# A change to a kernel

A Trainium2 kernel in raw Bass. Each change is traced through the code before it is run; then its result is given, and at the end why.

## The inputs

From the reference program:

~~~python
D_MODEL = 1024
BATCH = 1
SEQ = 256
DEPTH = 1
D_MIX = D_MODEL
D_CONV = D_MIX // 2
CONV_GROUPS = 8
D_GLA = D_MIX - D_CONV
GLA_HEADS = 4
HEAD_V = D_GLA // GLA_HEADS
HEAD_K = HEAD_V // 2
D_GLA_K = GLA_HEADS * HEAD_K
GATE_RANK = 16
GATE_NORMALIZER = 16.0
CHUNK = 64
D_FF = 2816
CONV_WIDTH = 3
EPS = 1e-6
SPLIT_SIZES = (D_CONV, D_CONV, D_CONV,
               D_GLA_K, D_GLA_K, D_GLA, D_GLA,
               GATE_RANK, GATE_RANK)
D_IN = sum(SPLIT_SIZES)
QBLK = 128
P_DIM = 256
MLA_HEADS = 8
Q_LORA = 256
KV_LORA = 128
NOPE_D = 64
ROPE_D = 32
V_D = 64
ROPE_THETA = 10000.0
ML_HEADS = 4
ML_HD = 128
ML_W = ML_HEADS * ML_HD
CONV_K = 4
MIX_W = MLA_HEADS * V_D + ML_W
IN_W = Q_LORA + KV_LORA + ROPE_D + ML_W + ML_W + ML_HEADS + ML_HEADS
N_GROUPS = 4
EXPERTS_PER_GROUP = 8
N_EXPERTS = N_GROUPS * EXPERTS_PER_GROUP
TOP_K = 2
D_EXPERT = 256
MOE_BLK = 128
_drawn_inputs = setup_inputs
def setup_inputs(seed=0):
    out = dict(first_inputs(seed))
    for name, value in second_inputs(seed + 1).items():
        if name != "x":
            out[name + "_2"] = value
    return out
def setup_inputs(seed=0):
    import zlib
    import numpy as np
    out = dict(_drawn_inputs(seed))
    spreads = {}
    factors = {'gate_bias_fwd': 2.871,
     'gate_bias_bwd': 2.804,
     'q_norm_g_2': 8.0,
     'kv_norm_g_2': 7.984,
     'conv_b_2': 3.882,
     'b_igate_2': 64.0,
     'mh_norm_g_2': 13.791,
     'ml_skip_2': 24.863,
     'b_router_group_2': 64.0,
     'b_router_expert_2': 42.057,
     'norm_ple_g_2': 64.0,
     'norm_ffn_g_2': 6.189}
    for name, (base, spread) in spreads.items():
        noise = np.random.default_rng([zlib.crc32(name.encode()), seed]).standard_normal(out[name].shape)
        drawn = base * np.exp(spread * noise) if base else spread * noise
        out[name] = jnp.asarray(drawn.astype(out[name].dtype))
    for name, factor in factors.items():
        out[name] = (out[name] * factor).astype(out[name].dtype)
    return out
~~~

## The kernel

This version passes the check below. Parts that the changes do not touch are left out, as marked.

~~~python
from contextlib import ExitStack
import numpy as np
import concourse.bass as bass
from concourse import mybir
F32 = mybir.dt.float32
F32R = mybir.dt.float32r
BF16 = mybir.dt.bfloat16
I32 = mybir.dt.int32
ALU = mybir.AluOpType
ACT = mybir.ActivationFunctionType
AX = mybir.AxisListType.X
P = 128
SEQ = 256
TB = SEQ // P
D = 1024
KD = D // P
# ... lines 17 to 19 left out
CH = 64
# ... lines 21 to 30 left out
A_SCALE = 1.0 / float(np.sqrt(NOPE + ROPE))
THETA = 10000.0
# ... lines 33 to 42 stand in the diff
def build(nc, a, out):
    with ExitStack() as ctx:
# ... lines 45 to 68 left out
        for group, steps in STEPS.items():
            base = 0
# ... lines 71 to 75 left out
        def sig(name):
            name = shared[name][0] if name in shared else name
            if name not in sems:
                sems[name] = ctx.enter_context(nc.semaphore(name))
            return sems[name]
        def sb(name, shape, dt=F32):
            return ctx.enter_context(nc.sbuf_tensor(name, shape, dt))
        ps = ctx.enter_context(nc.psum_tensor("ps", [P, 8, 512], F32))
        x_tok = sb("x_tok", [P, TB, D])
        hn = sb("hn", [P, TB, D])
        hT = sb("hT", [P, KD, SEQ])
        W_at = nc.sbuf_base
        W = sb("W", [P, SLOTS * UNIT])
        junk = sb("junk", [P, D])
        gbc = sb("gbc", [P, D])
        ident = sb("ident", [P, P])
        ones = sb("ones", [P, P])
# ... lines 93 to 95 left out
        prow = sb("prow", [P, P])
        par = sb("par", [P, P])
# ... lines 98 to 104 stand in the diff
            return [nc.alloc_sbuf_tensor_at(f"{name}_{part}", [P, n], F32R, offset=base + 4 * (word + k * n)).ap()
                    for k, part in enumerate(("high", "low"))]
        def slot(n):
            s = (n % SLOTS) * UNIT
            return W[:, s:s + UNIT]
# ... lines 110 to 114 left out
        off = [0]
        def take(n):
            o = off[0]
            off[0] += n
            assert off[0] <= NAR, off
            return arena[:, o:o + n]
        def v3(t, a_):
            return t.rearrange("p (a b) -> p a b", a=a_)
# ... lines 123 to 153 left out
        off[0] = 0
# ... lines 155 to 161 left out
        off[0] = 4224
# ... lines 163 to 167 left out
        brt = take(36)
        bif = take(2)
# ... lines 170 to 176 stand in the diff
        ptok = v3(take(512), 2)
        off[0] += -(arena_at // 4 + off[0]) % 8
        KEEP = off[0]
        w_up_hl = [v4(t, 4, KD) for t in split_pair("w_up", arena_at, KEEP, 4096)]
        uact_hl = [v4(t, 2, 2) for t in split_pair("uact", arena_at, KEEP + 8192, 1024)]
        hT_hl = [v3(t, KD) for t in split_pair("hT", W_at, 0, 2048)]
        w_dn_hl = [v3(t, 2) for t in split_pair("w_down", W_at, UNIT, 2048)]
        assert KEEP + 8192 + 2048 <= NAR
# ... lines 185 to 201 left out
        off[0] = 0
# ... lines 203 to 215 left out
        mmv = v3(small[:, 18:34], 8)
        mstd = small[:, 34:42]
# ... lines 218 to 245 stand in the diff
        w_in = a["w_in"][0].rearrange("(k p) n -> p k n", p=P)
        w_out = a["w_out"][0].rearrange("(k p) n -> p k n", p=P)
# ... lines 248 to 254 left out
        w_pg = a["w_ple_gate_2"][0].rearrange("(k p) n -> p k n", p=P)
        wA = W[:, 5 * UNIT:6 * UNIT][:, 0:KD * 416].rearrange("p (k n) -> p k n", k=KD)
        PAN = [W[:, s * UNIT:(s + 1) * UNIT].rearrange("p (k n) -> p k n", k=KD) for s in range(SLOTS)]
# ... lines 258 to 270 stand in the diff
        DN = [W[:, 4 * UNIT + s * 2048:4 * UNIT + (s + 1) * 2048].rearrange("p (i n) -> p i n", i=2) for s in (0, 1)]
        KV_AT = (((3, 0), (1, 0), (3, 256)), ((0, 0), (4, 0), (0, 256)))
# ... lines 273 to 276 left out
        def _(sp):
# ... lines 278 to 280 left out
            for n, (src, width) in enumerate(dense):
                if n == 1:
                    sp.wait_ge(sig("frow_landed"), 16)
                if n >= SLOTS:
                    sp.wait_ge(sig("panel_used"), n - SLOTS + 1)
                sp.dma_start(panel(n, width), src).then_inc(sig(f"landed{n % SLOTS}"), 16)
# ... lines 287 to 290 left out
            def load_up(i, s):
                for g in range(2):
                    sp.dma_start(U[s][:, :, g, :],
                                 w_up[:, :, bass.ds(i * 256 + g * D_FF, 256)]).then_inc(sig(f"up_landed{s}"), 16)
            def load_down(i, s):
                sp.dma_start(DN[s], w_down[:, bass.ds(i * 2, 2), :]).then_inc(sig(f"down_landed{s}"), 16)
# ... lines 297 to 323 left out
            sp.dma_start(PAN[0], w_in2[:, :, C2_XM:C2_XM + 512]).then_inc(sig("xm_landed"), 16)
            sp.dma_start(PAN[1], w_in2[:, :, C2_Z:C2_Z + 512]).then_inc(sig("zw_landed"), 16)
# ... lines 326 to 328 left out
            sp.dma_start(wm[:, 1], a["w_mk_2"][0].rearrange("h d e -> d h e")).then_inc(sig("wm_landed"), 16)
            sp.dma_start(wm[:, 2], a["w_mv_2"][0].rearrange("h d e -> d h e")).then_inc(sig("wm_landed"), 16)
# ... lines 331 to 375 stand in the diff
            sp.wait_ge(sig("stored"), 32)
        @block.gpsimd
        def _(pool):
            pool.memset(ident[:], 0.0).then_inc(sig("cleared"), 1)
            pool.memset(ones[:], 1.0).then_inc(sig("cleared"), 1)
# ... lines 381 to 387 left out
            pool.affine_select(out=ident[:], in_=ident[:], compare_op=ALU.not_equal, fill=1.0, base=0,
                               pattern=[[-1, P]], channel_multiplier=1).then_inc(sig("ident_ready"), 1)
            pool.memset(rmask.rearrange("p (c t) -> p c t", t=CH)[:, :, 0:1], 0.0).then_inc(sig("rmask_ready"), 1)
            pool.affine_select(out=mask2[:, 0, :], in_=mask2[:, 0, :], compare_op=ALU.is_ge, fill=0.0, base=0,
                               pattern=[[1, P]], channel_multiplier=-1).then_inc(sig("mask_cut"), 1)
            pool.affine_select(out=mask2[:, 1, :], in_=mask2[:, 1, :], compare_op=ALU.is_ge, fill=0.0, base=0,
                               pattern=[[-1, P]], channel_multiplier=1).then_inc(sig("mask_cut"), 1)
            pool.wait_ge(sig("mask_cut"), 2)
            pool.affine_select(out=mask2[:, :, 0:CH], in_=mask2[:, :, 0:CH], compare_op=ALU.is_ge, fill=0.0,
                               base=CH - 1, pattern=[[0, 2], [0, CH]], channel_multiplier=-1).then_inc(sig("mask_cut"), 1)
            pool.affine_select(out=mask2[:, :, CH:P], in_=mask2[:, :, CH:P], compare_op=ALU.is_ge, fill=0.0,
                               base=-CH, pattern=[[0, 2], [0, CH]], channel_multiplier=1).then_inc(sig("mask_cut"), 1)
# ... lines 400 to 405 left out
            for i in range(ROPE // 2):
                inv = float(np.float32(1.0) / np.float32(np.float32(THETA) ** (np.float32(2 * i) / np.float32(ROPE))))
# ... lines 408 to 414 stand in the diff
                               pattern=[[-1, 4], [0, P]], channel_multiplier=1).then_inc(sig("const2"), 1)
            pool.wait_ge(sig("const2"), 1)
            pool.affine_select(out=cmask[:, 0:P], in_=cmask[:, 0:P], compare_op=ALU.is_ge, fill=NEG, base=0,
                               pattern=[[1, P]], channel_multiplier=-1).then_inc(sig("const2"), 1)
            pool.wait_ge(sig("const2"), 2)
            pool.affine_select(out=ustrict, in_=ustrict, compare_op=ALU.is_gt, fill=0.0, base=0,
                               pattern=[[1, P]], channel_multiplier=-1).then_inc(sig("const2"), 1)
# ... lines 422 to 444 left out
        def _(act):
            def link(ins, count=[0]):
                count[0] += 1
                ins.then_inc(sig("act_chain"), 1)
                act.wait_ge(sig("act_chain"), count[0])
            act.dma_start(prow[0:NROW, :], a["rows"]).then_inc(sig("rows_landed"), 16)
            act.dma_start(frow3, a["conv_ffn"][0].rearrange("t (r c) -> r t c", c=P)).then_inc(sig("frow_landed"), 16)
            act.dma_start(gbc[:], a["norm_mix_post"][0:1, :].broadcast_to([P, D])).then_inc(sig("gbc_landed"), 16)
# ... lines 453 to 474 left out
            act.copy(lr[0:RANK], ps[0:RANK, 2, :].rearrange("p (d t) -> p d t", d=2)).then_inc(sig("lr_ready"), 1)
# ... lines 476 to 570 left out
            for h in range(2):
                act.wait_ge(sig("xm_done"), at("xm_done", h + 1))
                act.copy(xmT[:, 2 * h:2 * h + 2, 3:259], v3(ps[:, 6 + h, :], 2)).then_inc(sig("xm_ready"), 1)
            for h in range(2):
                act.wait_ge(sig("z2_done"), at("z2_done", h + 1))
                act.activation(szT[:, 2 * h:2 * h + 2, :], v3(ps[:, 2 + h, :], 2), ACT.Silu).then_inc(sig("sz_ready"), 1)
            for h in range(M_HEADS):
                act.wait_ge(sig("conv2_done"), at("conv2_done", h + 1))
                act.activation(xcT[:, h, :], xcT[:, h, :], ACT.Silu, bias=par_c("conv_b_2", h)).then_inc(sig("xc_ready"), 1)
            for hp in range(4):
                act.wait_ge(sig("qa_done"), at("qa_done", hp + 1))
                act.copy(qTa[0:64, 2 * hp:2 * hp + 2, :], v3(ps[0:64, 2 * (hp % 2), :], 2)).then_inc(sig("qn_ready"), 1)
            for hp in range(4):
                act.wait_ge(sig("ka_done"), at("ka_done", hp + 1))
                act.copy(kTa[0:64, 2 * hp:2 * hp + 2, :], v3(ps[0:64, 4 + hp, :], 2)).then_inc(sig("kn_ready"), 1)
            for b in range(TB):
                act.wait_ge(sig("v2_done"), at("v2_done", b + 1))
                act.copy(v2[:, b, :], ps[:, b, :]).then_inc(sig("v2_ready"), 1)
            act.wait_ge(sig("ucol_ready"), at("ucol_ready", 1))
            act.activation(ufl, ufl, ACT.Exp, scale=-1.0).then_inc(sig("floor_ready"), 1)
            for h in range(2):
                act.wait_ge(sig("mq_done"), at("mq_done", h + 1))
                act.copy(mqT[:, 2 * h:2 * h + 2, :], v3(ps[:, 6 + h, :], 2)).then_inc(sig("mq_ready"), 1)
            for h in range(2):
                act.wait_ge(sig("mk_done"), at("mk_done", h + 1))
                act.mul(mkT[:, 2 * h:2 * h + 2, :], v3(ps[:, h, :], 2), float(P) ** -0.5).then_inc(sig("mk_ready"), 1)
            for b in range(TB):
                act.wait_ge(sig("mv_done"), at("mv_done", b + 1))
                act.copy(vext[:, b, :, 0:128], v3(ps[:, 3 - b, :], 4)).then_inc(sig("mv_ready"), 1)
# ... lines 600 to 602 left out
            for i in range(2 * 4 + 2):
# ... lines 604 to 611 left out
                if 1 <= i <= 8:
# ... lines 613 to 616 left out
                    act.copy(PTs[(i - 1) % 2][:, 0:n, :], v3(ps[:, 2 + (i - 1) % 2, 0:n * P], n)).then_inc(sig("PTs_ready"), 1)
                if i >= 2 and i % 2 == 1:
                    hp = (i - 2) // 2
                    act.wait_ge(sig("pv_done"), i - 1)
                    act.copy(hT[:, hp, :], ps[:, 4 + hp % 2, 0:256]).then_inc(sig("at_ready"), 1)
            for h in range(M_HEADS):
                act.activation(xcT[:, h, :], xcT[:, h, :], ACT.Copy, scale=par_c("ml_skip_2", h)).then_inc(sig("skip_ready"), 1)
# ... lines 624 to 627 left out
            act.activation(g4[1], g4[1], ACT.Exp).then_inc(sig("rt_exp"), 1)
# ... lines 629 to 660 stand in the diff
                    act.wait_ge(sig("pg_done"), 2 * b + half + 1)
                    act.activation(sgate[:, b, 512 * half:512 * half + 512], ps[:, 4 + 2 * b + half, :],
# ... lines 663 to 665 left out
        def _(dve):
            def link(ins, count=[0]):
                count[0] += 1
                ins.then_inc(sig("dve_chain"), 1)
                dve.wait_ge(sig("dve_chain"), count[0])
# ... lines 671 to 690 left out
            def post_norm(r):
                dve.wait_ge(sig("gbc_landed"), 16 * (r + 1))
                for b in range(TB):
# ... lines 694 to 698 left out
                    dve.tensor_tensor(x_tok[:, b, :], x_tok[:, b, :], hn[:, b, :], ALU.add).then_inc(sig("x_ready"), 1)
            norm(0, "norm_mix_pre")
            for d, name in enumerate(("gate_bias_fwd", "gate_bias_bwd")):
                dve.wait_ge(sig("pre_done"), at("pre_done", d + 1))
                dve.tensor_tensor(v3(zz[:, d, :], 2), v3(ps[:, 4 + d, :], 2),
                                  par_c(name, 0, 2).unsqueeze(2).broadcast_to([P, 2, SEQ]), ALU.add).then_inc(sig("z_ready"), 1)
# ... lines 705 to 719 left out
            dve.sem_inc(sig("rest_ready"), 1)
# ... lines 721 to 732 left out
            for tap in range(3):
                for t in range(4):
                    w = par_c("conv_a", 4 * tap + t)
                    src = mT[:, t, tap:tap + 256]
                    if tap == 0:
                        ins = dve.tensor_scalar(cv[:, t, :], src, w, None, ALU.mult)
                    else:
                        ins = dve.scalar_tensor_tensor(cv[:, t, :], src, w, cv[:, t, :], ALU.mult, ALU.add)
# ... lines 741 to 758 left out
            for k in range(3):
                dve.wait_ge(sig("kv_done"), at("kv_done", 3))
                for d in range(2):
                    bank, o = KV_AT[d][k]
                    kv = v3(ps[:, bank, o:o + 256], 2)
                    if k == 0:
                        ins = dve.tensor_copy(S_st[:, 3 * d], kv)
# ... lines 766 to 909 left out
            for hp in range(4):
                dve.wait_ge(sig("qa_done"), at("qa_done", hp + 1))
                bank = 2 * (hp % 2)
# ... lines 913 to 941 left out
            for i in range(9):
# ... lines 943 to 951 left out
                if i < 8 and i % 2 == 1:
# ... lines 953 to 962 left out
                    dve.tensor_tensor(hmt.rearrange("p b (h e) -> p b h e", h=4)[:, :, h, :], nd[:, :, 0:128],
                                      den.unsqueeze(2).broadcast_to([P, 2, P]), ALU.mult).then_inc(sig("hm_ready"), 1)
# ... lines 965 to 969 left out
            dve.sem_inc(sig("mvar_ready"), 1)
# ... lines 971 to 985 left out
            for b in range(TB):
                dve.wait_ge(sig("y2_done"), at("y2_done", b + 1))
                dve.tensor_tensor(x_tok[:, b, :], x_tok[:, b, :],
                                  ps[:, 4 + 2 * b:6 + 2 * b, :].rearrange("p a b -> p (a b)"), ALU.add).then_inc(sig("x_ready"), 1)
            norm(3, "norm_ffn_g_2")
            dve.memset(RK, -1.0).then_inc(sig("rt_clear"), 1)
            dve.memset(WK, 0.0).then_inc(sig("rt_clear"), 1)
# ... lines 993 to 1017 left out
            link(dve.scalar_tensor_tensor(em, e32[1], 3 * NEG, em, ALU.mult, ALU.add))
            first_max(em, sm[2], e32[2], io32, N_EXP)
            dve.tensor_tensor(sm[4], sm[2], sm[1], ALU.subtract).then_inc(sig("msub_ready"), 1)
            dve.wait_ge(sig("rt_exp"), 2)
            link(dve.tensor_reduce(sm[5], g4[1], AX, ALU.add))
            link(dve.scalar_tensor_tensor(sm[5], sm[4], 1.0, sm[5], ALU.add, ALU.mult))
            link(dve.reciprocal(sm[6], sm[5]))
            link(dve.tensor_tensor(sm[7], sm[6], sm[4], ALU.mult))
# ... lines 1026 to 1089 stand in the diff
                                  ps[:, 4 + 2 * b:6 + 2 * b, :].rearrange("p a b -> p (a b)"), ALU.add).then_inc(sig("x_ready"), 1)
            norm(4, "norm_ple_g_2")
            for b in range(TB):
                dve.wait_ge(sig("pw_done"), b + 1)
                for half in range(2):
                    dve.wait_ge(sig("sgate_ready"), 2 * b + half + 1)
                    o = (slice(None), b, slice(512 * half, 512 * half + 512))
# ... lines 1097 to 1105 left out
        def _(pe):
# ... lines 1107 to 1123 left out
            def landed(n):
                pe.wait_ge(sig(f"landed{n % SLOTS}"), 16 * (n // SLOTS + 1))
# ... lines 1126 to 1190 left out
            for k in range(3):
                for d in range(2):
                    c = (k, 3 - k)[d]
                    b, r = c // 2, 64 * (c % 2)
                    bank, o = KV_AT[d][k]
# ... lines 1196 to 1251 left out
            def up(p, q):
# ... lines 1253 to 1260 left out
            def down(p, q):
# ... lines 1262 to 1321 left out
            pe.sem_inc(sig("xm_used"), 1)
# ... lines 1323 to 1330 left out
            pe.sem_inc(sig("zw_used"), 1)
# ... lines 1332 to 1334 left out
            for hp in range(4):
                bank = 2 * (hp % 2)
# ... lines 1337 to 1364 left out
            pe.sem_inc(sig("uq_used"), 1)
# ... lines 1366 to 1395 left out
            pe.sem_inc(sig("wm_used"), 1)
# ... lines 1397 to 1463 left out
            for b in range(TB):
                for half in range(2):
                    pe.wait_ge(sig(f"wo{half}_landed"), 16)
# ... lines 1467 to 1471 left out
            pe.sem_inc(sig("wo_used"), 1)
# ... lines 1473 to 1483 left out
            pe.matmul(ps[:, 3, 0:32], ustrict, e32[3][:, 0, :], start=True, stop=True)
            pe.matmul(ps[:, 3, 32:64], ones[:], e32[3][:, 0, :], start=True, stop=False)
            pe.matmul(ps[:, 3, 32:64], ustrict, e32[3][:, 1, :], start=False, stop=True)
            pe.matmul(ps[:, 3, 64:96], ones[:], e32[3][:, 0, :], start=True, stop=False)
            pe.matmul(ps[:, 3, 64:96], ones[:], e32[3][:, 1, :], start=False, stop=True).then_inc(sig("rank_done"), 1)
            pe.wait_ge(sig("x_ready"), 6)
# ... lines 1490 to 1583 stand in the diff
                        last = pe.matmul(ps[:, 2 * b + half, :], pT[:, k, b * P:(b + 1) * P], wple[:, k, 512 * half:512 * half + 512],
                                         start=(k == 0), stop=(k == 1))
# ... lines 1586 to 1600 stand in the diff
    import concourse.bacc as _bacc
    from concourse import mybir as _mybir
    from concourse.bass_utils import run_bass_kernel_spmd as _run
    nc = _bacc.Bacc("TRN2", target_bir_lowering=False, num_devices=1)
# ... lines 1605 to 1610 stand in the diff
        args[name] = nc.dram_tensor(f"in_{name}_dram", a.shape, _mybir.dt.from_np(a.dtype), kind="ExternalInput").ap()
    out = nc.dram_tensor("out_0_dram", (1, SEQ, D), F32, kind="ExternalOutput").ap()
# ... lines 1613 to 1615 left out
~~~

## The check

Each version is built for the chip and then run in the instruction-level simulator with its race detector on. The run must end, and the outputs must be finite and agree with the reference within bounds. A version can fail by a data race, a semaphore race, a deadlock, NaN or inf, wrong values, a read of memory that it has not written, or a refusal by the build. The simulator fills memory that was never written with NaN and refuses most reads of bytes that still belong to an earlier tile. The race detector takes semaphore waits and drains, with what follows from them, as order. Queue order serves between TensorE's matmuls and transposes, except in the row-tile case below; on another engine it does not order a compute instruction's write after an earlier compute instruction's read, whatever the distance. It also counts as data races, when nothing orders them, two engines on one PSUM bank and 32-partition quadrant, reads included; two matmuls from different row tiles of one tiling mode into one bank and quadrant; and two Pool instructions in which different Q7 cores both read or both write the same 16 partitions, the cores being counted from each operand's start partition. A wait on an engine's compute instruction covers its earlier compute instructions. Most reads of SBUF or PSUM bytes last written under another tensor's name are refused, padding included.

## Change 1, to the kernel above

~~~diff
--- before.py
+++ after.py
@@ -33,10 +33,16 @@
 M_HEADS = 4
 C2_KR, C2_XM, C2_Z, C2_I = QL + KVL, QL + KVL + ROPE, QL + KVL + ROPE + 512, QL + KVL + ROPE + 1024
 N_EXP, N_GRP, EPG, F_EXP = 32, 4, 8, 256
-NEP = N_EXP // 2
-CAP = 64
+COLS = 4
+CAP = P // COLS
+NGRP8 = N_EXP // COLS
+MAXR = SEQ // CAP
+UPC, DNC = 4, 2
+CPG = UPC + DNC
+NCHUNK = NGRP8 * CPG
 UNIT = 4096
 SLOTS = 6
+RING = SLOTS + 1
 ROWS = (("norm_mix_pre", 8), ("norm_ffn_pre", 8), ("conv_a", 12), ("gate_bias_fwd", 2), ("gate_bias_bwd", 2),
         ("gla_head_norm", 1), ("norm_mix_g_2", 8), ("q_norm_g_2", 2), ("kv_norm_g_2", 1), ("conv_w_2", 16),
         ("conv_b_2", 4), ("mh_norm_g_2", 4), ("ml_skip_2", 4), ("norm_ffn_g_2", 8), ("norm_ple_g_2", 8))
@@ -98,7 +104,7 @@
         stat = sb("stat", [P, 64])
         small = sb("small", [P, 48])
         cw = sb("cw", [P, 132])[:]
-        NAR = 18688
+        NAR = 19072
         arena_at = nc.sbuf_base
         arena = sb("arena", [P, NAR])
         def split_pair(name, base, word, n):
@@ -170,7 +176,7 @@
         invrow = take(32)
         sgn = take(1)
         icol = take(1)
-        iot = take(64)
+        iot = take(SEQ)
         ustrict = take(P)
         onesr = take(256)
         posi = onesr
@@ -218,28 +224,36 @@
         ang, angr = hmt[:, 0, 0:256], hmt[:, 0, 256:512]
         rtb = [hmt[:, 1, 0:512], hmt[:, 0, 0:512]]
         off[0] = 0
-        OH = [v3(take(256), 2) for _ in range(2)]
-        OHW = [v3(take(256), 2) for _ in range(2)]
-        SC = [take(256) for _ in range(2)]
-        aT = [v3(take(256), 2) for _ in range(2)]
-        sg = [take(256) for _ in range(2)]
-        atok = [take(256) for _ in range(2)]
-        rkp = [take(4) for _ in range(2)]
-        wkp = [take(4) for _ in range(2)]
+        OH = v3(take(256), 2)
+        OHW = v3(take(256), 2)
+        SC = take(256)
+        aT = v3(take(256), 2)
+        sg = take(256)
+        atok = take(256)
         off[0] = KEEP
-        xg = [v3(take(1024), KD) for _ in range(2)]
-        Yp = [v3(take(1024), 2) for _ in range(2)]
-        RK = take(64)
-        WK = take(64)
+        xg = v3(take(1024), KD)
+        Yp = v3(take(1024), 2)
+        RK = v3(take(64), 2)
+        WK = v3(take(64), 2)
         Lg = v3(take(72), 2)
         e32 = [v3(take(64), 2) for _ in range(6)]
         g4 = [v3(take(8), 2) for _ in range(4)]
         sm = [take(2) for _ in range(12)]
-        nrf = take(8)
-        nri = nrf[:, 4:5].bitcast(I32)
+        rcnt = take(8)
+        rgt = take(56)
+        rtab = take(16)
+        rint = take(16).bitcast(I32)
         pT = v3(take(512), 2)
         sgate = v3(take(2048), 2)
-        assert off[0] <= NAR, off
+        XSLOT = NAR - UNIT
+        assert off[0] <= XSLOT, off
+        def ring(n):
+            m = n % RING
+            return W[:, m * UNIT:(m + 1) * UNIT] if m < SLOTS else arena[:, XSLOT:XSLOT + UNIT]
+        def up_chunk(n):
+            return ring(n).rearrange("p (c k n) -> p c k n", c=COLS, k=2)
+        def down_chunk(n):
+            return ring(n).rearrange("p (c n) -> p c n", c=COLS)
         def par_c(name, i, n=1):
             c = col[name] + i
             return par[:, c:c + n]
@@ -258,13 +272,9 @@
         uq = W[:, 2 * UNIT:2 * UNIT + 1536].rearrange("p (k n) -> p k n", k=2)
         ukv = W[:, 2 * UNIT + 1536:2 * UNIT + 2560]
         wm = W[:, 3 * UNIT:3 * UNIT + 1536].rearrange("p (m h e) -> p m h e", m=3, h=M_HEADS)
-        wple = W[:, 2 * UNIT:2 * UNIT + 2048].rearrange("p (k n) -> p k n", k=2)
-        GU = [[W[:, (3 * q + e) * UNIT:(3 * q + e + 1) * UNIT].rearrange("p (k g n) -> p k g n", k=KD, g=2)
-               for e in range(2)] for q in range(2)]
-        DE = [W[:, (3 * q + 2) * UNIT:(3 * q + 3) * UNIT].rearrange("p (e f n) -> p e f n", e=2, f=2) for q in range(2)]
-        w_ge = a["w_gate_e_2"][0].rearrange("e (k p) n -> p e k n", p=P)
-        w_ue = a["w_up_e_2"][0].rearrange("e (k p) n -> p e k n", p=P)
-        w_de = a["w_down_e_2"][0].rearrange("e (f p) n -> p e f n", p=P)
+        w_moe = a["w_moe"]
+        wple = ring(NCHUNK)[:, 0:2048].rearrange("p (k n) -> p k n", k=2)
+        wpg = [ring(NCHUNK + 1 + h).rearrange("p (k n) -> p k n", k=KD) for h in range(2)]
         def panel(n, width=512):
             return slot(n)[:, 0:KD * width].rearrange("p (k n) -> p k n", k=KD)
         U = [W[:, s * UNIT:(s + 1) * UNIT].rearrange("p (k g n) -> p k g n", k=KD, g=2) for s in (2, 3)]
@@ -331,45 +341,28 @@
             sp.dma_start(PAN[4], w_o[:, :, 0:512]).then_inc(sig("wo0_landed"), 16)
             sp.wait_ge(sig("a2_used"), 1)
             sp.dma_start(PAN[5], w_o[:, :, 512:1024]).then_inc(sig("wo1_landed"), 16)
-            def load_gu(expert, q, e):
-                for g, w in ((0, w_ge), (1, w_ue)):
-                    sp.dma_start(GU[q][e][:, :, g, :], w[:, bass.ds(expert, 1), :, :].rearrange("p e k n -> p (e k) n"))\
-                      .then_inc(sig(f"gu{e}_landed{q}"), 16)
-            def load_de(expert, q):
-                sp.dma_start(DE[q], w_de[:, bass.ds(expert, 2), :, :]).then_inc(sig(f"de_landed{q}"), 16)
-            sp.wait_ge(sig("xm_used"), 1)
-            load_gu(0, 0, 0)
-            sp.wait_ge(sig("zw_used"), 1)
-            load_gu(1, 0, 1)
-            sp.wait_ge(sig("uq_used"), 1)
-            load_de(0, 0)
-            sp.wait_ge(sig("wm_used"), 1)
-            load_gu(2, 1, 0)
-            sp.wait_ge(sig("wo_used"), 1)
-            load_gu(3, 1, 1)
-            load_de(2, 1)
+            def load_chunk(n):
+                g, j = divmod(n, CPG)
+                sp.dma_start(ring(n), w_moe[g, j]).then_inc(sig(f"ring{n % RING}_landed"), 16)
+            for n, name in enumerate(("xm_used", "zw_used", "uq_used", "wm_used", "wo_used", "wo_used", "wo_used")):
+                sp.wait_ge(sig(name), 1)
+                load_chunk(n)
             sp.wait_ge(sig("rounds_ready"), 1)
-            rounds = sp.value_load(nri[0:1, :], min_val=1, max_val=SEQ // CAP)
-            def reload_pair(h, t, q):
-                first, second, turn = t * 2, t * 2 + 1, h + 1
-                if not isinstance(t, int):
-                    first, second = sp.snap(first), sp.snap(second)
-                turn = sp.snap(turn)
-                for e in range(2):
-                    sp.wait_ge(sig(f"gu{e}_used{q}"), turn)
-                    load_gu((first, second)[e], q, e)
-                sp.wait_ge(sig(f"de_used{q}"), turn)
-                load_de(first, q)
-            with sp.Fori(0, rounds) as r:
-                with sp.Fori(0, NEP // 2 - 1) as i:
-                    for q in range(2):
-                        reload_pair(r * (NEP // 2) + i, i * 2 + 2 + q, q)
-                for q in range(2):
-                    reload_pair(r * (NEP // 2) + NEP // 2 - 1, q, q)
-            sp.wait_ge(sig("slots_free"), 1)
-            sp.dma_start(wple, a["w_ple_2"][0].rearrange("(k p) n -> p k n", p=P)).then_inc(sig("wple_landed"), 16)
-            sp.dma_start(PAN[3], w_pg[:, :, 0:512]).then_inc(sig("pg0_landed"), 16)
-            sp.dma_start(PAN[4], w_pg[:, :, 512:1024]).then_inc(sig("pg1_landed"), 16)
+            for n in range(RING, NCHUNK + 3):
+                g, j = divmod(n - RING, CPG)
+                if j == 0 or n == RING:
+                    ends = sp.value_load(rint[0:1, 8 + g:9 + g], min_val=1, max_val=NGRP8 * MAXR)
+                if j < UPC:
+                    sp.wait_ge(sig("upw_used"), ends * UPC + (j + 1))
+                else:
+                    sp.wait_ge(sig("downw_used"), ends * DNC + (j - UPC + 1))
+                if n < NCHUNK:
+                    load_chunk(n)
+                elif n == NCHUNK:
+                    sp.dma_start(wple, a["w_ple_2"][0].rearrange("(k p) n -> p k n", p=P)).then_inc(sig(f"ring{n % RING}_landed"), 16)
+                else:
+                    h = n - NCHUNK - 1
+                    sp.dma_start(wpg[h], w_pg[:, :, 512 * h:512 * h + 512]).then_inc(sig(f"ring{n % RING}_landed"), 16)
             for b in range(TB):
                 sp.wait_ge(sig("out_ready"), b + 1)
                 sp.dma_start(out[0, b * P:(b + 1) * P, :], hn[:, b, :]).then_inc(sig("stored"), 16)
@@ -408,7 +401,7 @@
                 pool.memset(invrow[0:1, i:ROPE:ROPE // 2], inv).then_inc(sig("cleared2"), 1)
                 n += 1
                 pool.wait_ge(sig("cleared2"), n)
-            pool.iota(iot, pattern=[[1, 64]], base=0, channel_multiplier=0,
+            pool.iota(iot, pattern=[[1, SEQ]], base=0, channel_multiplier=0,
                       allow_small_or_imprecise_dtypes=True).then_inc(sig("cleared2"), 1)
             pool.wait_ge(sig("cleared2"), n + 1)
             pool.affine_select(out=sel4[0:4], in_=sel4[0:4], compare_op=ALU.not_equal, fill=-1.0, base=0,
@@ -629,32 +622,25 @@
             act.wait_ge(sig("msub_ready"), at("msub_ready", 1))
             act.activation(sm[4], sm[4], ACT.Exp).then_inc(sig("rt_exp"), 1)
             act.wait_ge(sig("rounds_ready"), 1)
-            rounds = act.value_load(nri[0:1, :], min_val=1, max_val=SEQ // CAP)
-            for name in ("sc_ready", "sg_ready", "ypa_ready", "aT_ready"):
-                act.sem_inc(sig(name), 2)
-            def scatter_out(n, q):
-                act.wait_ge(sig("oht_done"), n + 3)
-                act.copy(SC[q], ps[:, 3, 0:256]).then_inc(sig("sc_ready"), 1)
-            def expert_act(n, q):
-                act.wait_ge(sig("u_done"), n + 3)
-                act.activation(sg[q], ps[:, 2, 0:F_EXP], ACT.Silu).then_inc(sig("sg_ready"), 1)
-            def rows_out(n, q):
-                act.wait_ge(sig("d_done"), n + 3)
-                act.copy(Yp[q][:, 0, :], ps[:, 3, :]).then_inc(sig("ypa_ready"), 1)
-            def act_step(n, q, more=True):
-                expert_act(n, q)
-                act.wait_ge(sig("at_done"), n + 3)
-                if more:
-                    scatter_out(n + 1, 1 - q)
-                act.copy(aT[q], v3(ps[:, 3, 256:512], 2)).then_inc(sig("aT_ready"), 1)
-                rows_out(n, q)
-            with act.Fori(0, rounds) as r:
-                scatter_out(r * NEP, 0)
-                act_step(r * NEP, 0)
-                with act.Fori(0, NEP // 2 - 1) as i:
-                    act_step(r * NEP + i * 2 + 1, 1)
-                    act_step(r * NEP + i * 2 + 2, 0)
-                act_step(r * NEP + NEP - 1, 1, more=False)
+            for name in ("sc_ready", "sg_ready", "ypa_ready", "ypb_ready", "aT_ready"):
+                act.sem_inc(sig(name), 1)
+            def act_step(n):
+                act.wait_ge(sig("upw_used"), n * UPC + 2 * UPC)
+                act.activation(sg, ps[:, 2, 0:F_EXP], ACT.Silu).then_inc(sig("sg_ready"), 1)
+                act.wait_ge(sig("oht_done"), n + 2)
+                act.copy(SC, ps[:, 3, 0:256]).then_inc(sig("sc_ready"), 1)
+                act.wait_ge(sig("at_done"), n + 2)
+                act.copy(aT, v3(ps[:, 3, 256:512], 2)).then_inc(sig("aT_ready"), 1)
+                act.wait_ge(sig("downw_used"), n * DNC + 2 * DNC)
+                act.copy(Yp[:, 1, :], ps[:, 2, :]).then_inc(sig("ypb_ready"), 1)
+                act.copy(Yp[:, 0, :], ps[:, 3, :]).then_inc(sig("ypa_ready"), 1)
+            begun = 0
+            for g in range(NGRP8):
+                rounds = act.value_load(rint[0:1, g:g + 1], min_val=1, max_val=MAXR)
+                with act.Fori(0, rounds) as r:
+                    act_step(begun + r)
+                if g + 1 < NGRP8:
+                    begun = act.value_load(rint[0:1, 8 + g:9 + g], min_val=1, max_val=NGRP8 * MAXR)
             norm(4)
             for b in range(TB):
                 for half in range(2):
@@ -1026,64 +1012,49 @@
             dve.tensor_tensor(e32[3], e32[1], e32[2], ALU.add).then_inc(sig("sel_ready"), 1)
             link(dve.tensor_tensor(e32[1], e32[1], wide(sm[6], N_EXP), ALU.mult))
             link(dve.tensor_tensor(e32[2], e32[2], wide(sm[7], N_EXP), ALU.mult))
-            link(dve.tensor_tensor(WK.rearrange("p (e b) -> p b e", b=2), e32[1], e32[2], ALU.add))
+            link(dve.tensor_tensor(WK, e32[1], e32[2], ALU.add))
             dve.wait_ge(sig("rank_done"), at("rank_done", 1))
             dve.wait_ge(sig("sel_ready"), at("sel_ready", 1))
             link(dve.scalar_tensor_tensor(e32[4], v3(ps[:, 3, 0:64], 2), 1.0, e32[3], ALU.add, ALU.mult))
-            link(dve.tensor_scalar(RK.rearrange("p (e b) -> p b e", b=2), e32[4], -1.0, None, ALU.add))
-            link(dve.tensor_reduce(nrf[:, 0:1], ps[:, 3, 64:96], AX, ALU.max))
-            for n in range(SEQ // CAP):
-                link(dve.tensor_scalar(nrf[:, 1 + (n > 0):2 + (n > 0)], nrf[:, 0:1], CAP * n + 0.5, None, ALU.is_gt))
-                if n:
-                    link(dve.tensor_tensor(nrf[:, 1:2], nrf[:, 1:2], nrf[:, 2:3], ALU.add))
-            dve.tensor_copy(nri, nrf[:, 1:2]).then_inc(sig("rounds_ready"), 1)
+            link(dve.tensor_scalar(RK, e32[4], -1.0, None, ALU.add))
+            link(dve.tensor_reduce(rcnt, ps[:, 3, 64:96].rearrange("p (g c) -> p g c", c=COLS), AX, ALU.max))
+            marks = iot.rearrange("p (m t) -> p m t", t=CAP)[:, 1:MAXR, 0]
+            link(dve.tensor_tensor(v3(rgt, 8), rcnt.unsqueeze(2).broadcast_to([P, NGRP8, MAXR - 1]),
+                                   marks.unsqueeze(1).broadcast_to([P, NGRP8, MAXR - 1]), ALU.is_gt))
+            link(dve.tensor_reduce(rtab[:, 0:8], v3(rgt, 8), AX, ALU.add))
+            link(dve.tensor_scalar(rtab[:, 0:8], rtab[:, 0:8], 1.0, None, ALU.add))
+            link(dve.tensor_tensor_scan(rtab[:, 8:16], ones[:, 0:8], rtab[:, 0:8], 0.0, ALU.mult, ALU.add))
+            dve.tensor_copy(rint, rtab).then_inc(sig("rounds_ready"), 1)
+            dve.memset(Yp, 0.0).then_inc(sig("step_clear"), 1)
+            dve.memset(SC, 0.0).then_inc(sig("step_clear"), 1)
             dve.wait_ge(sig("rounds_ready"), 1)
-            rounds = dve.value_load(nri[0:1, :], min_val=1, max_val=SEQ // CAP)
-            for name in ("oh_ready", "xg_ready", "a_ready", "ypb_ready"):
-                dve.sem_inc(sig(name), 2)
-            dve.sem_inc(sig("cols_ready"), 2)
-            def one_hot(n, t, q):
-                dve.wait_ge(sig("g_done"), n + 1)
-                dve.tensor_copy(rkp[q], RK[:, bass.ds(t * 4, 4)]).then_inc(sig("rk_ready"), 1)
-                dve.tensor_copy(wkp[q], WK[:, bass.ds(t * 4, 4)]).then_inc(sig("cols_ready"), 1)
-                dve.wait_ge(sig("rk_ready"), n + 1)
-                dve.wait_ge(sig("cols_ready"), n + 3)
-                for e in range(2):
-                    for b in range(TB):
-                        r_, w_ = (v[q][:, 2 * e + b:2 * e + b + 1] for v in (rkp, wkp))
-                        o = slice(CAP * e, CAP * e + CAP)
-                        dve.tensor_scalar(OH[q][:, b, o], iot, r_, None, ALU.is_equal).then_inc(sig("oh_part"), 1)
-                        ins = dve.tensor_scalar(OHW[q][:, b, o], iot, r_, w_, ALU.is_equal, ALU.mult)
-                        ins.then_inc(sig("oh_ready") if (e, b) == (1, 1) else sig("oh_part"), 1)
-            def gathered(n, q):
-                dve.wait_ge(sig("g_done"), n + 3)
-                for h in range(2):
-                    ins = dve.tensor_tensor(xg[q][:, 4 * h:4 * h + 4, :], v3(ps[:, h, :], 4),
-                                            par_c("norm_ffn_g_2", 4 * h, 4).unsqueeze(2).broadcast_to([P, 4, P]), ALU.mult)
-                    ins.then_inc(sig("xg_ready") if h else sig("xg_half"), 1)
-            def gate_up(n, q):
-                dve.wait_ge(sig("sg_ready"), n + 3)
-                dve.tensor_tensor(atok[q], sg[q], ps[:, 2, F_EXP:2 * F_EXP], ALU.mult).then_inc(sig("a_ready"), 1)
-            def rows_out(n, q):
-                dve.wait_ge(sig("d_done"), n + 3)
-                dve.tensor_copy(Yp[q][:, 1, :], ps[:, 2, :]).then_inc(sig("ypb_ready"), 1)
-            def dve_step(n, t, q, more=True):
-                if more:
-                    one_hot(n + 1, t + 1, 1 - q)
-                gate_up(n, q)
-                if more:
-                    gathered(n + 1, 1 - q)
-                rows_out(n, q)
-            with dve.Fori(0, rounds) as r:
-                one_hot(r * NEP, 0, 0)
-                gathered(r * NEP, 0)
-                dve_step(r * NEP, 0, 0)
-                with dve.Fori(0, NEP // 2 - 1) as i:
-                    dve_step(r * NEP + i * 2 + 1, i * 2 + 1, 1)
-                    dve_step(r * NEP + i * 2 + 2, i * 2 + 2, 0)
-                dve_step(r * NEP + NEP - 1, NEP - 1, 1, more=False)
-                dve.tensor_scalar(RK, RK, -float(CAP), None, ALU.add).then_inc(sig("rk_down"), 1)
-                dve.wait_ge(sig("rk_down"), r + 1)
+            for name in ("oh_ready", "ohw_ready", "xga_ready", "xgb_ready", "a_ready"):
+                dve.sem_inc(sig(name), 1)
+            def dve_step(n, g, r):
+                e0 = COLS * g
+                rank = RK[:, :, e0:e0 + COLS].unsqueeze(3).broadcast_to([P, 2, COLS, CAP])
+                wt = WK[:, :, e0:e0 + COLS].unsqueeze(3).broadcast_to([P, 2, COLS, CAP])
+                slots = iot[:, bass.ds(r * CAP, CAP)].unsqueeze(1).unsqueeze(1).broadcast_to([P, 2, COLS, CAP])
+                oh4, ohw4 = (t.rearrange("p b (c s) -> p b c s", c=COLS) for t in (OH, OHW))
+                dve.wait_ge(sig("gxb_done"), n + 1)
+                dve.tensor_tensor(oh4, slots, rank, ALU.is_equal).then_inc(sig("oh_ready"), 1)
+                dve.wait_ge(sig("oh_ready"), n + 2)
+                dve.wait_ge(sig("oht_done"), n + 1)
+                dve.tensor_tensor(ohw4, oh4, wt, ALU.mult).then_inc(sig("ohw_ready"), 1)
+                for h, name in ((0, "a"), (1, "b")):
+                    dve.wait_ge(sig(f"gx{name}_done"), n + 2)
+                    dve.tensor_tensor(xg[:, 4 * h:4 * h + 4, :], v3(ps[:, h, :], 4),
+                                      par_c("norm_ffn_g_2", 4 * h, 4).unsqueeze(2).broadcast_to([P, 4, P]),
+                                      ALU.mult).then_inc(sig(f"xg{name}_ready"), 1)
+                dve.wait_ge(sig("sg_ready"), n + 2)
+                dve.tensor_tensor(atok, sg, ps[:, 2, F_EXP:2 * F_EXP], ALU.mult).then_inc(sig("a_ready"), 1)
+            begun = 0
+            for g in range(NGRP8):
+                rounds = dve.value_load(rint[0:1, g:g + 1], min_val=1, max_val=MAXR)
+                with dve.Fori(0, rounds) as r:
+                    dve_step(begun + r, g, r)
+                if g + 1 < NGRP8:
+                    begun = dve.value_load(rint[0:1, 8 + g:9 + g], min_val=1, max_val=NGRP8 * MAXR)
             dve.wait_ge(sig("moe_done"), 1)
             for b in range(TB):
                 dve.tensor_tensor(x_tok[:, b, :], x_tok[:, b, :],
@@ -1490,94 +1461,80 @@
             for n in range(4):
                 pe.matmul(ps[:, 4 + n, :], zb[:, 0:P], zb[:], start=True, stop=False, skip_group_check=True)
             pe.wait_ge(sig("rounds_ready"), 1)
-            rounds = pe.value_load(nri[0:1, :], min_val=1, max_val=SEQ // CAP)
-            for name in ("oht_done", "g_done", "u_done", "at_done", "d_done", "scatter_done"):
-                pe.sem_inc(sig(name), 2)
-            def turn(n, q):
-                pe.wait_ge(sig("oh_ready"), n + 3)
+            pe.wait_ge(sig("step_clear"), 2)
+            for name, n in (("gxa_done", 1), ("gxb_done", 1), ("oht_done", 1), ("at_done", 1), ("upw_used", UPC), ("downw_used", DNC)):
+                pe.sem_inc(sig(name), n)
+            def landed_chunk(n):
+                pe.wait_ge(sig(f"ring{n % RING}_landed"), 16 * (n // RING + 1))
+            def gather(n):
+                pe.wait_ge(sig("oh_ready"), n + 2)
+                for h, name in ((0, "a"), (1, "b")):
+                    pe.wait_ge(sig(f"xg{name}_ready"), n + 1)
+                    for k in range(4 * h, 4 * h + 4):
+                        for b in range(TB):
+                            last = pe.matmul(ps[:, h, (k % 4) * P:(k % 4 + 1) * P], hn[:, b, k * P:(k + 1) * P], OH[:, b, :],
+                                             start=(b == 0), stop=(b == 1))
+                    last.then_inc(sig(f"gx{name}_done"), 1)
+            def expert_up(n, g):
+                pe.wait_ge(sig("ypb_ready"), n + 1)
+                for j in range(UPC):
+                    landed_chunk(CPG * g + j)
+                    if j % 2 == 0:
+                        pe.wait_ge(sig("xga_ready" if j == 0 else "xgb_ready"), n + 2)
+                    for kk in range(2):
+                        k = 2 * j + kk
+                        for c in range(COLS):
+                            last = pe.matmul(ps[CAP * c:CAP * c + CAP, 2, :], xg[:, k, CAP * c:CAP * c + CAP],
+                                             up_chunk(CPG * g + j)[:, c, kk, :], start=(k == 0), stop=(k == KD - 1))
+                    last.then_inc(sig("upw_used"), 1)
+            def scatter(n):
                 pe.wait_ge(sig("ypa_ready"), n + 1)
-                for b in range(TB):
-                    last = pe.transpose(ps[:, 3, b * P:(b + 1) * P], OHW[q][:, b, :], ident[:])
-                last.then_inc(sig("oht_done"), 1)
-            def turn_act(n, q):
-                pe.wait_ge(sig("a_ready"), n + 3)
-                for f in range(2):
-                    last = pe.transpose(ps[:, 3, 256 + f * P:256 + (f + 1) * P], atok[q][:, f * P:(f + 1) * P], ident[:])
-                last.then_inc(sig("at_done"), 1)
-            def gather(n, q):
-                pe.wait_ge(sig("xg_ready"), n + 2)
-                for k in range(KD):
-                    for b in range(TB):
-                        last = pe.matmul(ps[:, k // 4, (k % 4) * P:(k % 4 + 1) * P], hn[:, b, k * P:(k + 1) * P], OH[q][:, b, :],
-                                         start=(b == 0), stop=(b == 1))
-                last.then_inc(sig("g_done"), 1)
-            def expert_up(n, h, q):
-                pe.wait_ge(sig("xg_ready"), n + 3)
-                pe.wait_ge(sig("ypb_ready"), n + 2)
-                for e in range(2):
-                    pe.wait_ge(sig(f"gu{e}_landed{q}"), h * 32 + 32)
-                for k in range(KD):
-                    for e in range(2):
-                        last = pe.matmul(ps[CAP * e:CAP * e + CAP, 2, :], xg[q][:, k, CAP * e:CAP * e + CAP],
-                                         GU[q][e][:, k, :, :], start=(k == 0), stop=(k == KD - 1))
-                last.then_inc(sig("u_done"), 1)
-                pe.wait_ge(sig("u_done"), n + 3)
-                pe.sem_inc(sig(f"gu0_used{q}"), 1)
-                pe.sem_inc(sig(f"gu1_used{q}"), 1)
-            def scatter(n, q):
-                pe.wait_ge(sig("ypa_ready"), n + 3)
-                pe.wait_ge(sig("ypb_ready"), n + 3)
+                pe.wait_ge(sig("ypb_ready"), n + 1)
+                pe.wait_ge(sig("sc_ready"), n + 1)
                 for b in range(TB):
                     for half in range(2):
-                        last = pe.matmul(ps[:, 4 + 2 * b + half, :], SC[q][:, b * P:(b + 1) * P], Yp[q][:, half, :],
+                        last = pe.matmul(ps[:, 4 + 2 * b + half, :], SC[:, b * P:(b + 1) * P], Yp[:, half, :],
                                          start=False, stop=True, skip_group_check=True)
                 last.then_inc(sig("scatter_done"), 1)
-            def expert_down(n, h, q):
-                pe.wait_ge(sig("aT_ready"), n + 3)
-                pe.wait_ge(sig(f"de_landed{q}"), h * 16 + 16)
-                for half, bank in ((0, 3), (1, 2)):
-                    for f in range(2):
-                        for e in range(2):
-                            last = pe.matmul(ps[CAP * e:CAP * e + CAP, bank, :], aT[q][:, f, CAP * e:CAP * e + CAP],
-                                             DE[q][:, e, f, 512 * half:512 * half + 512], start=(f == 0), stop=(f == 1))
-                last.then_inc(sig("d_done"), 1)
-                pe.wait_ge(sig("d_done"), n + 3)
-                pe.sem_inc(sig(f"de_used{q}"), 1)
-            def pe_step(n, h, q):
-                expert_up(n, h, q)
-                scatter(n - 1, 1 - q)
-                turn(n + 1, 1 - q)
-                turn_act(n, q)
-                gather(n + 1, 1 - q)
-                expert_down(n, h, q)
-            with pe.Fori(0, rounds) as r:
-                n0, h0 = r * NEP, r * (NEP // 2)
-                turn(n0, 0)
-                gather(n0, 0)
-                expert_up(n0, h0, 0)
-                pe.wait_ge(sig("sc_ready"), n0 + 3)
-                turn(n0 + 1, 1)
-                turn_act(n0, 0)
-                gather(n0 + 1, 1)
-                expert_down(n0, h0, 0)
-                with pe.Fori(0, NEP // 2 - 1) as i:
-                    pe_step(n0 + i * 2 + 1, h0 + i, 1)
-                    pe_step(n0 + i * 2 + 2, h0 + i + 1, 0)
-                expert_up(n0 + NEP - 1, h0 + NEP // 2 - 1, 1)
-                scatter(n0 + NEP - 2, 0)
-                turn_act(n0 + NEP - 1, 1)
-                expert_down(n0 + NEP - 1, h0 + NEP // 2 - 1, 1)
-                scatter(n0 + NEP - 1, 1)
-            pe.wait_ge(sig("scatter_done"), rounds * NEP + 2)
+            def turn(n):
+                pe.wait_ge(sig("ohw_ready"), n + 2)
+                for b in range(TB):
+                    last = pe.transpose(ps[:, 3, b * P:(b + 1) * P], OHW[:, b, :], ident[:])
+                last.then_inc(sig("oht_done"), 1)
+            def turn_act(n):
+                pe.wait_ge(sig("a_ready"), n + 2)
+                for f in range(2):
+                    last = pe.transpose(ps[:, 3, 256 + f * P:256 + (f + 1) * P], atok[:, f * P:(f + 1) * P], ident[:])
+                last.then_inc(sig("at_done"), 1)
+            def expert_down(n, g):
+                pe.wait_ge(sig("aT_ready"), n + 2)
+                for f in range(DNC):
+                    landed_chunk(CPG * g + UPC + f)
+                    for half, bank in ((1, 2), (0, 3)):
+                        for c in range(COLS):
+                            last = pe.matmul(ps[CAP * c:CAP * c + CAP, bank, :], aT[:, f, CAP * c:CAP * c + CAP],
+                                             down_chunk(CPG * g + UPC + f)[:, c, 512 * half:512 * half + 512],
+                                             start=(f == 0), stop=(f == 1))
+                    last.then_inc(sig("downw_used"), 1)
+            def pe_step(n, g):
+                gather(n)
+                expert_up(n, g)
+                scatter(n)
+                turn(n)
+                turn_act(n)
+                expert_down(n, g)
+            begun = 0
+            for g in range(NGRP8):
+                rounds = pe.value_load(rint[0:1, g:g + 1], min_val=1, max_val=MAXR)
+                with pe.Fori(0, rounds) as r:
+                    pe_step(begun + r, g)
+                begun = pe.value_load(rint[0:1, 8 + g:9 + g], min_val=1, max_val=NGRP8 * MAXR)
+            scatter(begun)
+            pe.wait_ge(sig("scatter_done"), begun + 1)
             pe.sem_inc(sig("moe_done"), 1)
-            for q in range(2):
-                for e in range(2):
-                    pe.wait_ge(sig(f"gu{e}_landed{q}"), rounds * (NEP * 16) + 32)
-                pe.wait_ge(sig(f"de_landed{q}"), rounds * (NEP * 8) + 16)
-            pe.sem_inc(sig("slots_free"), 1)
             norm(4)
             pe.wait_ge(sig("pT_ready"), at("pT_ready", 1))
-            pe.wait_ge(sig("wple_landed"), 16)
+            landed_chunk(NCHUNK)
             for b in range(TB):
                 for half in range(2):
                     for k in range(2):
@@ -1586,15 +1543,15 @@
                 last.then_inc(sig("pw_done"), 1)
             for b in range(TB):
                 for half in range(2):
-                    pe.wait_ge(sig(f"pg{half}_landed"), 16)
+                    landed_chunk(NCHUNK + 1 + half)
                     for k in range(KD):
-                        last = pe.matmul(ps[:, 4 + 2 * b + half, :], hT[:, k, b * P:(b + 1) * P], PAN[3 + half][:, k, :],
+                        last = pe.matmul(ps[:, 4 + 2 * b + half, :], hT[:, k, b * P:(b + 1) * P], wpg[half][:, k, :],
                                          start=(k == 0), stop=(k == KD - 1))
                     last.then_inc(sig("pg_done"), 1)
 _INS = ["x", "norm_mix_post", "norm_ffn_post", "w_in", "gate_up_fwd", "gate_up_bwd", "w_out", "w_up",
         "conv_ffn", "w_down", "p_2", "positions_2", "w_in_2", "w_uq_2", "w_ukv_2", "w_mq_2", "w_mk_2", "w_mv_2",
         "b_igate_2", "b_fgate_2", "w_o_2", "w_router_group_2", "b_router_group_2", "w_router_expert_2",
-        "b_router_expert_2", "w_gate_e_2", "w_up_e_2", "w_down_e_2", "w_ple_2", "w_ple_gate_2",
+        "b_router_expert_2", "w_ple_2", "w_ple_gate_2",
         "final_norm_g_2"]
 def kernel(**inputs):
     import numpy as _np
@@ -1605,6 +1562,10 @@
     arrays, args = {}, {}
     laid_out = {name: inputs[name] for name in _INS}
     laid_out["rows"] = _np.concatenate([_np.asarray(inputs[name]).reshape(-1, P) for name, _ in ROWS])
+    up = _np.concatenate([_np.asarray(inputs[name])[0] for name in ("w_gate_e_2", "w_up_e_2")], axis=2)
+    up = up.reshape(NGRP8, COLS, UPC, 2, P, 2 * F_EXP).transpose(0, 2, 4, 1, 3, 5).reshape(NGRP8, UPC, P, UNIT)
+    down = _np.asarray(inputs["w_down_e_2"])[0].reshape(NGRP8, COLS, DNC, P, D).transpose(0, 2, 3, 1, 4).reshape(NGRP8, DNC, P, UNIT)
+    laid_out["w_moe"] = _np.concatenate([up, down], axis=1)
     for name, value in laid_out.items():
         a = _np.ascontiguousarray(value)
         arrays[f"in_{name}_dram"] = a
~~~

### Trace

1. The hunks, in the diff's order.
   - Constants: `COLS = 4`, `CAP = 32`, `NGRP8 = 8`, `MAXR = 8`, `CPG = 6`, `NCHUNK = 48`, `RING = 7`.
   - `NAR` goes from 18688 to 19072 words, and `iot` from 64 to 256.
   - The expert tiles `OH, OHW, SC, aT, sg, atok, xg, Yp` become single-buffered. New tiles are `rcnt, rgt, rtab, rint`, plus a seventh ring slot at `XSLOT` in the arena.
   - `GU`/`DE` views give way to `ring(n)`, with `w_moe`, `wple` and `wpg`.
   - SP: `load_chunk` with `ring{m}_landed`, `upw_used`, `downw_used`, and `ends` read from `rint`.
   - Pool: a wider iota. ACT: a new `act_step` (banks 2, 3). DVE: the round table, memsets of `Yp` and `SC`, and a new `dve_step` (banks 0, 1, 2).
   - PE: `gather` (banks 0, 1), `expert_up` (bank 2), `scatter` (banks 4 to 7), `turn` and `turn_act` (bank 3), `expert_down` (banks 2, 3).
   - Host: the weights are packed into `w_moe`.

2. Space. `iot` adds 192 words below `KEEP`, and `NAR` adds 384. The assertion `KEEP + 8192 + 2048 <= NAR` held at 18688, so the old `KEEP` was at most 8448 and the new one at most 8640. 8640 + 10240 = 18880, below 19072. Above `KEEP` the tiles are 1024 + 1024 + 64 + 64 + 72 + 384 + 32 + 24 + 8 + 56 + 16 + 16 + 512 + 2048 = 5344 words. 8640 + 5344 = 13984, below `XSLOT` = 14976. SBUF as a whole grows by 1536 bytes, and its total cannot be formed because declarations are left out.

3. Round table. `rcnt` is the maximum of four expert counts, giving [P,8]. `marks` picks `iot` at 32, 64, ..., 224, seven values, and `rgt` is [P,8,7] = 56 words. A count of 32 gives 0 marks passed and 1 round; a count of 33 gives 2. The scan computes 1 * state + value, an inclusive sum in `rtab[:, 8:16]`. The `link` calls order each read after its write, and `rounds_ready` guards `rint`. Is `iot` written by then? Pool waits on its iota through `cleared2` before it builds `sel4` and `ustrict`, and `rank_done` follows matmuls that read `ustrict`. How PE waits for `ustrict` is in left-out lines.

4. Ring counts. For n = 7, g = 0 and j = 0, so SP waits for `upw_used >= ends*4 + 1`. PE starts it at 4, and the last step of the group brings it to 4 + (ends-1)*4 + 1 after chunk 0, which is the same number. For n = 11, j = 4, the wait is `downw_used >= ends*2 + 1`, and the supply is 2 + (ends-1)*2 + 1. The last n = 50 gives g = 7, j = 1, reading `rint[15]`. `landed_chunk(48)` waits for 112: slot 6 has loads 6, 13, 20, 27, 34, 41, 48, seven in all. n = 49 waits for 128 with eight loads. These agree.

5. Weight layout. Up chunk j holds [p, c, kk, 512] with row (2j+kk)*128 + p, matched by `k = 2 * j + kk`. Down chunk f holds [p, c, 1024], matched by `aT[:, f, ...]`. The outputs `ps[CAP * c:CAP * c + CAP, ...]` start at partitions 0, 32, 64, 96, so the four start=True matmuls clear separate quadrants. Per the Trainium skill's PSUM page, the written bits are cleared per bank and quadrant, so the groups do not disturb each other.

6. Banks 0 and 1, step n = 0. `oh_ready` is 1 + 1 = 2 and PE waits for 2; `xga_ready >= 1` is met by the initial increment. DVE waits for `gxa_done >= 2`, then reads bank 0 while PE writes bank 1. At n = 1 PE needs `xga_ready >= 2`, supplied by the step 0 read. That side closes.

7. `OH` rewritten at step n: its matmul readers are covered by `gxb_done >= n + 1`. Its DVE reader in step n-1 (`ohw4`) comes before `xga_ready`, which PE waits for in `expert_up(n-1)`. From there `upw_used` leads to ACT, and `sg_ready` back to DVE. The write is ordered after that read. `OHW` is covered by `oht_done >= n + 1`.

8. Bank 2. `expert_up(n)` waits for `ypb_ready >= n + 1`, the previous ACT read. ACT reads the gate half after `upw_used >= 4n + 8`, and DVE reads the up half after `sg_ready`. `expert_down` is behind `a_ready >= n + 2` (in `turn_act`) and `aT_ready >= n + 2`, which cover both reads. Closed.

9. Bank 3, step 0. PE runs:
   - `scatter(0)`;
   - `turn(0)`: transposes to `ps[:, 3, 0:256]`, making `oht_done` 2;
   - `turn_act(0)`: `pe.wait_ge(sig("a_ready"), n + 2)`, then transposes to `ps[:, 3, 256:512]`.

   ACT runs `sg`, then `act.wait_ge(sig("oht_done"), n + 2)` and `act.copy(SC, ps[:, 3, 0:256])`, and only then waits for `at_done`. Is the `SC` copy finished before the second pair of transposes starts?

10. What does `a_ready = 2` imply? DVE's `atok` product waits for `sg_ready >= 2`. ACT increments that on the Silu, which stands before the `SC` copy in its queue. A wait on the Silu covers earlier ACT work, not the later copy. DVE's `oht_done >= n + 1` wait is for the preceding step. The only PE wait on `sc_ready` is `n + 1` in `scatter(n)`; at n = 0 it is met by the initial increment, and the copy's own increment to 2 is required only by the next scatter. No path leads from the `SC` copy of step n to `turn_act(n)`.

11. Does the other direction close it? ACT waits for `at_done >= n + 2` only after the `SC` copy, before `aT`. The replaced code had `act.wait_ge(sig("at_done"), n + 3)` before `scatter_out(n + 1, 1 - q)`, putting its bank 3 read after both pairs of transposes. The new order lost that.

12. Timing supports an actual overlap. `a_ready` depends on `expert_up`, so DVE can finish `atok` while PE runs the four 512-column scatter matmuls. `turn_act` can then follow `turn` directly, exactly as ACT is released by `oht_done`. The columns are disjoint (0:256 against 256:512), but bank and all four quadrants are the same. The Trainium skill's PSUM page says that a TensorE write and a ScalarE read in one bank and quadrant collide even at disjoint columns.

13. Remaining places. `SC` and `Yp` are cleared by DVE, and PE waits for `step_clear >= 2` before any step, so ACT's later writes through `oht_done` and `downw_used` are ordered. The final `scatter(begun)` makes `scatter_done` = begun + 1, as awaited. `iot[:, bass.ds(r * CAP, CAP)]` reaches at most 224 + 32 = 256. Earlier users of the `XSLOT` words stand in left-out lines, with `wo_used` as the gate.

14. Weighing: counts, shapes and ring reuse agree, and no cyclic wait appeared. The fault is in bank 3, met in the first expert step: ACT's `SC` read and PE's `turn_act` write have no order in either direction. The detector needs no unlucky timing beyond that missing order. The forecast is a data race by PSUM bank conflict.

Verdict before the run: it fails with a data race (chance of passing: 4 in 100).

### Result

The version failed with a data race.

~~~text
PsumBankConflict: PSUM bank conflict (core 0): Activation READ(ps) and the earlier PE WRITE(ps) both use PSUM bank 3, partitions 0-31, and nothing orders them: the earlier instruction is PE instruction #2102 and engine Activation is only synchronized with PE instructions through #2100.
Prior Instruction I-4168 :  PE Matmult out=[dt.float32@ps_set+1920:[[4096, 128], [1, 128]]] in=[dt.float32@ident_set:[[128, 128], [1, 128]], dt.float32@arena_set+1408:[[19072, 128], [1, 128]]] start_tensor_calc=True stop_tensor_calc=True is_transpose=True tile_size=(128, 128) tile_position=(0, 0)  update:S[at_done]++1
Current Instruction I-1035 : ACT TensorCopy wait:S[oht_done]>=R[Activation_tmp_1032] out=[dt.float32@arena_set+512:[[19072, 128], [1, 256]]] in=[dt.float32@ps_set+1536:[[4096, 128], [1, 256]]]  update:S[sc_ready]++1
~~~

## Trying a fix

Step 10 found it. The `ps_set+1920` write is `turn_act`'s second transpose, PE #2102, which signals `at_done`; ACT's `SC` read at `ps_set+1536` knows PE only through #2100, from `oht_done`. PE must wait for this step's `sc_ready` before `turn_act` writes.

~~~diff
--- before.py
+++ after.py
@@ -1504,4 +1504,5 @@
             def turn_act(n):
                 pe.wait_ge(sig("a_ready"), n + 2)
+                pe.wait_ge(sig("sc_ready"), n + 2)
                 for f in range(2):
                     last = pe.transpose(ps[:, 3, 256 + f * P:256 + (f + 1) * P], atok[:, f * P:(f + 1) * P], ident[:])
~~~

The initial increment plus n + 1 copies make `sc_ready` n + 2, so both `turn_act` transposes follow the bank 3 read. The copy needs only `upw_used` and `oht_done`, both signalled by PE before this wait, so no cycle arises. The other reads of banks 2 and 3 already have return signals. No space is added. What remains is a hidden fault in later steps, the ring's seventh slot with its left-out former users, or the tail; that is a modest risk. Chance of passing: 84 in 100.

The patched version passed the check.

The pass bears out that the missing order was the only fault the check found, here and in later steps and the tail; the patched version was not run on a chip. The patch cures the fault. `scatter`'s own `sc_ready` wait now orders nothing further and could go. No other printed place needs mending.

## Why change 1 failed

The deciding rule is per bank and 32-partition quadrant, reads included, as the check and the Trainium skill's PSUM page have it. That page measured such collisions with wrong read data on trn2, so a chip is exposed whenever the accesses overlap (not run).

Before the change, the first `SC` copy of a round was not behind an `at_done` wait from that round; there PE ran `pe.wait_ge(sig("sc_ready"), n0 + 3)` before its next write to bank 3. Later copies stood behind `at_done`, and PE's next write waited for `aT_ready`, queued after them.

The trace in hindsight. The forecast was right. Step 10 decided it, by following `a_ready` back to the Silu and no further, and step 11 closed the reverse direction. The recounts hold: 8640 + 5344 = 13984, 112 and 128 for the ring waits, and `ends*4 + 1`. Step 12's overlap in time is a guess that no run measured. Step 14's "first expert step" fits the code, but the message prints no step number. Steps 3 and 13 rest on left-out lines for PE's wait on `ustrict` and for the earlier users of the `XSLOT` words. The patched version's pass settles both doubts for the checker, along with SBUF space, ring counts and weight layout, which the patch leaves alone.

To carry over. When a rewritten loop keeps two products in one PSUM bank and reorders their evacuations, check each read against each TensorE write to the same bank and quadrants. One of the two must be ordered after the other by waits or drains and what follows from them, for instance by a wait for the other, or for a compute instruction queued after the other on its engine; a wait on something queued before it is not enough. Disjoint columns give no protection.
